# A change to a kernel

A Trainium2 kernel in Tile. Each change is traced through the code before it is run; then its result is given, and at the end why.

## The inputs

From the reference program:

~~~python
D_MODEL = 1024
BATCH = 1
SEQ = 256
DEPTH = 2
GRID_W = 64
CTX_LEN = 256
EPS = 1e-6
N_MOD = 6
ATTN_HEADS = 8
ATTN_KV_HEADS = 2
HEAD_DIM = 64
AXIS_DIM = HEAD_DIM // 2
ROPE_THETA = 10000.0
Q_BLOCK = 128
SSM_HEADS = 8
SSM_HEAD_DIM = 64
SSM_D_INNER = SSM_HEADS * SSM_HEAD_DIM
SSM_GROUPS = 2
SSM_STATE = 64
SSM_CONV_W = 3
SSM_CHUNK = 128
SSM_CONV_DIM = SSM_D_INNER + 2 * SSM_GROUPS * SSM_STATE
Q_DIM = ATTN_HEADS * HEAD_DIM
KV_DIM = ATTN_KV_HEADS * HEAD_DIM
IDX_K = Q_DIM
IDX_V = IDX_K + KV_DIM
IDX_Z = IDX_V + KV_DIM
IDX_XBC = IDX_Z + SSM_D_INNER
IDX_DT = IDX_XBC + SSM_CONV_DIM
IN_PROJ_DIM = IDX_DT + 2 * SSM_HEADS
MIX_OUT_DIM = Q_DIM + SSM_D_INNER
SC_CONV_W = 3
FFN_HIDDEN = -(-(8 * D_MODEL) // (3 * 256)) * 256
N_EVEN = (DEPTH + 1) // 2
N_ODD = DEPTH // 2
DEPTH_2 = 1
HG_HEADS = 4
HG_HEAD_DIM = 128
HG_WIDTH = HG_HEADS * HG_HEAD_DIM
DN_HEADS = 4
DN_HEAD_DIM = 128
DN_WIDTH = DN_HEADS * DN_HEAD_DIM
MIX_WIDTH = HG_WIDTH + DN_WIDTH
HG_CHUNK = 32
def setup_inputs(seed=0):
    out = dict(first_inputs(seed))
    for name, value in second_inputs(seed + 1).items():
        if name != "x":
            out[name + "_2"] = value
    return out
def setup_inputs(seed=0):
    import zlib
    import numpy as np
    out = dict(_drawn_inputs(seed))
    spreads = {}
    factors = {'ctx': 2.712,
     'hy_q_norm': 8.0,
     'hy_k_norm': 8.0,
     'hy_conv_b': 5.29,
     'hy_d_skip': 5.712,
     'hy_ssm_norm': 3.952,
     'ctx_2': 4.111,
     'c_ctx_2': 6.227,
     'norm1_w_2': 8.0,
     'norm2_w_2': 5.552,
     'hg_norm_w_2': 8.0,
     'dn_norm_w_2': 8.0,
     'b_group_2': 8.0,
     'b_expert_2': 53.019,
     'final_norm_w_2': 7.98}
    for name, (base, spread) in spreads.items():
        noise = np.random.default_rng([zlib.crc32(name.encode()), seed]).standard_normal(out[name].shape)
        drawn = base * np.exp(spread * noise) if base else spread * noise
        out[name] = jnp.asarray(drawn.astype(out[name].dtype))
    for name, factor in factors.items():
        out[name] = (out[name] * factor).astype(out[name].dtype)
    return out
~~~

## The kernel

This version passes the check below. Parts that the changes do not touch are left out, as marked.

~~~python
from contextlib import ExitStack
import numpy as np
import concourse.bass as bass
import concourse.tile as tile
from concourse import mybir
from concourse._compat import with_exitstack
F32 = mybir.dt.float32
F32R = mybir.dt.float32r
U32 = mybir.dt.uint32
I32 = mybir.dt.int32
AF = mybir.ActivationFunctionType
ALU = mybir.AluOpType
AX = mybir.AxisListType
PSUM = bass.MemoryType.PSUM
DRAM = bass.MemoryType.DRAM
P = 128
D = 1024
KT = D // P
EPS = 1e-6
_COLS = [
    ("c1", 8), ("c1c", 8), ("c2", 8), ("c2c", 8),
    ("nm0", 8), ("nm1", 8), ("nf0", 8), ("nf1", 8), ("n12", 8), ("n22", 8),
# ... lines 23 to 25 left out
_ROWS = [
# ... lines 27 to 29 left out
_CST = [
# ... lines 31 to 33 left out
def _offsets(spec):
    o, out = 0, {}
    for n, w in spec:
        out[n] = (o, w)
        o += w
    return out, o
_COFF, _CW = _offsets(_COLS)
_ROFF, _RW = _offsets(_ROWS)
_SOFF, _SW = _offsets(_CST)
_BIG = ["x", "ctx", "ctx_2", "ada_w", "ffn_w_gate", "ffn_w_up", "ffn_w_down", "hy_w_in", "hy_w_out",
        "sc_w_in", "sc_w_out", "w_mod_2", "w_in_2", "w_out_2", "w_gate_2", "w_up_2", "w_down_2"]
_SHAPES = {
# ... lines 46 to 55 left out
    def put(name, v):
        o, w = _SOFF[name]
        c[:, o:o + w] = np.asarray(v, np.float32).reshape(P, w)
# ... lines 59 to 88 left out
    def vec(v):
        return v.reshape(-1, P).T
    def mat(w):
        return w.reshape(KT, P, -1).transpose(1, 0, 2).reshape(P, -1)
# ... lines 93 to 119 left out
def tile_model(ctx: ExitStack, tc: tile.TileContext, aps: dict, out: bass.AP, dbg=None):
    nc = tc.nc
    stop = (dbg or {}).get("stop")
    cp = ctx.enter_context(tc.tile_pool(name="cp", bufs=1))
    ring = ctx.enter_context(tc.tile_pool(name="ring", bufs=1))
    sp = ctx.enter_context(tc.tile_pool(name="sp", bufs=2))
    dram = ctx.enter_context(tc.tile_pool(name="dram", bufs=1, space=DRAM))
    NRAW, NHL = 3, 3
    cols_sb = cp.tile([P, _CW], F32, name="cols_sb")
    rows_sb = cp.tile([P, _RW], F32, name="rows_sb")
    cst = cp.tile([P, _SW], F32, name="cst")
# ... lines 131 to 133 left out
    def col(n):
        o, w = _COFF[n]
        return cols_sb[:, o:o + w]
    def row(n):
        o, w = _ROFF[n]
        return rows_sb[:, o:o + w]
    def cs(n):
        o, w = _SOFF[n]
        return cst[:, o:o + w]
    ident, ones = cs("ident"), cs("ones")
# ... lines 144 to 146 left out
    def banks(**tags):
        pst.close()
        psum["pool"] = pst.enter_context(tc.tile_pool(name="ps" + "".join(tags), bufs=1, space=PSUM))
        psum["tags"] = tags
    banks(A=5, F=2, G=1)
    def bank(name="b", tag=None):
        t = tag or tagsel[0]
        return psum["pool"].tile([P, 512], F32, tag=t, name=name, bufs=psum["tags"][t])
    side = []
    rate = [1]
    def pool(name):
        return tc.tile_pool(name=name, bufs=1, side="right" if tagsel[0] == "F" else "left")
# ... lines 159 to 173 left out
    def drain():
        while side:
            pump()
    def mm(o, l, r, start=True, stop=True):
        nc.tensor.matmul(o, l, r, start=start, stop=stop)
    def mm3(o, l, r, start, stop):
        mm(o, l[0], r[0], start, False)
        mm(o, l[0], r[1], False, False)
        mm(o, l[1], r[0], False, stop)
    def f32(a):
        return a.bitcast(F32)
    cidx = [0]
    def evict(o, i):
        cidx[0] += 1
        if cidx[0] % 2:
            nc.scalar.copy(o, i)
        else:
            nc.vector.tensor_copy(o, i)
    def split_to(hi, lo, src):
        nc.scalar.copy(hi, src)
        nc.vector.tensor_sub(lo, src, f32(hi))
    def raw_tile(src, a, n):
        raw = ring.tile([P, 2048], F32, tag="raw", name="raw", bufs=NRAW)
        v = raw[:, :a * n].rearrange("p (a n) -> p a n", a=a)
        nc.sync.dma_start(v, src)
        return v
    def wsplit(raw, a, n):
        r = 1024 // n
        out = []
        for k0 in range(0, a, r):
            m = min(r, a - k0)
            hi = ring.tile([P, 1024], F32R, tag="whi", name="whi", bufs=NHL)
            lo = ring.tile([P, 1024], F32R, tag="wlo", name="wlo", bufs=NHL)
            hi = hi[:, :m * n].rearrange("p (a n) -> p a n", a=m)
            lo = lo[:, :m * n].rearrange("p (a n) -> p a n", a=m)
            split_to(hi, lo, raw[:, k0:k0 + m, :])
            out += [(hi[:, k, :], lo[:, k, :]) for k in range(m)]
        return out
    def wtile(src, a, n):
        r = wsplit(raw_tile(src, a, n), a, n)
        pump(rate[0])
        return r
    def wsrc(w, k0, nk, c0, n):
        return w[k0 * P:(k0 + nk) * P, c0:c0 + n].rearrange("(a p) n -> p a n", p=P)
    negh = cp.tile([P, 64], F32, name="negh")
    nc.gpsimd.memset(negh, -0.5)
    def rsq(o, i, scale, eps, shape=None):
        nc.gpsimd.tensor_scalar(o, i, scale, eps, op0=ALU.mult, op1=ALU.add)
        n = 1
        for s in o.shape[1:]:
            n *= s
        e = negh[:o.shape[0], :n]
        if len(o.shape) == 3:
            e = e.rearrange("p (a b) -> p a b", a=o.shape[1])
        nc.gpsimd.tensor_tensor(o, o, e, op=ALU.pow)
    csil = {}
    for s, (a, b) in (("1", ("c1", "c1c")), ("2", ("c2", "c2c"))):
        t = cp.tile([P, KT, 32], F32, name="csil" + s)
        nc.gpsimd.memset(t, 0.0)
        nc.scalar.activation(t[:, :, 0], col(a), AF.Silu)
        nc.scalar.activation(t[:, :, 1], col(b), AF.Silu)
        csil[s] = t
    MATS = [(aps["ada_w"][0], "1"), (aps["ada_w"][1], "1"), (aps["w_mod_2"], "2")]
    def run(g):
        try:
            while True:
                next(g)
        except StopIteration as e:
            return e.value
    def gemv(m, s):
        w, cn = MATS[m]
        o = bank("gv", "G")
        bs = sp.tile([4, 512], F32, tag="gvb", name="gvb", bufs=1)
        nc.gpsimd.dma_start(bs, aps["bias"][m, s])
        for kt in range(KT):
            raw = ring.tile([P, 2048], F32, tag="raw", name="raw", bufs=NRAW)
            nc.sync.dma_start(raw, w[kt * P:(kt + 1) * P, s * 2048:(s + 1) * 2048])
            for g in range(4):
                mm(o[32 * g:32 * g + 32, :], csil[cn][:, kt, :], raw[:, g * 512:(g + 1) * 512], kt == 0, False)
            yield
        for g in range(4):
            mm(o[32 * g:32 * g + 32, :], cs("sel")[:4, g * 32:(g + 1) * 32], bs, False, True)
        r = sp.tile([P, 512], F32, tag="gvr", name="gvr", bufs=1)
        nc.scalar.copy(r, o)
        return r
    def gv_cols(r, nr, name):
        t = bank()
        for j in range(4):
            nc.tensor.transpose(t[:, j * P:(j + 1) * P], r[:, j * P:(j + 1) * P], ident)
        v = t.rearrange("p (j g r) -> p r g j", j=4, g=4)
        outs = []
        for i in range(nr):
            c = cp.tile([P, 4, 4], F32, name=f"{name}_{i}")
            nc.vector.tensor_copy(c, v[:, i])
            outs.append(c.rearrange("p g j -> p (g j)"))
        return outs
    def gv_row(r, half, name):
        d = dram.tile([2, 512], F32, name=name + "_d")
        nc.gpsimd.dma_start(d, r[64 * half:64 * half + 33:32, :])
        return d
    def bc_row(d, gp):
        b = gp.tile([P, D], F32, name="gbc")
        nc.gpsimd.dma_start(b, d.rearrange("a b -> (a b)").unsqueeze(0).to_broadcast([P, D]))
        return b
    MOD = {}
    def need(k):
        while k not in MOD:
            pump()
        return MOD[k]
    def mods(m, parts):
        for i in parts:
            r = yield from gemv(m, i)
            if i == 0:
                MOD[f"c1_{m}"] = gv_cols(r, 1 if m == 1 else 2, f"ma{m}")
            elif i == 1:
                MOD[f"g1_{m}"] = gv_row(r, 0, f"g1_{m}")
                MOD[f"sh2_{m}"] = gv_cols(r, 1, f"mb{m}")[0][:, 8:16]
            else:
                MOD[f"sc2_{m}"] = gv_cols(r, 1, f"mc{m}")[0][:, 0:8]
                MOD[f"g2_{m}"] = gv_row(r, 1, f"g2_{m}")
    def acol(sc, nw, name):
        a = cp.tile([P, 8], F32, name=name)
        nc.vector.scalar_tensor_tensor(a, sc, 1.0, nw, op0=ALU.add, op1=ALU.mult)
        return a
    def rstd_of(x, np_):
        jk = np_.tile([P, D], F32, tag="junk", name="junk", bufs=1)
        ss = sp.tile([P, 1], F32, tag="ss", name="ss", bufs=4)
        nc.scalar.activation(jk, x, AF.Square, accum_out=ss)
        rs = sp.tile([P, 1], F32, tag="rs", name="rs", bufs=4)
        rsq(rs, ss, 1.0 / D, EPS)
        return rs
    def norm_mod(*args, **kw):
        run(norm_steps(*args, **kw))
    def norm_steps(xs, a, sh, hi, lo, off, src=None, xsplit=None):
        with pool("nrm") as np_:
            xn = []
            for b in range(2):
                n = np_.tile([P, D], F32, tag="xn", name="xn", bufs=2)
# ... lines 312 to 321 left out
            for k in range(KT):
# ... lines 323 to 325 left out
                h = np_.tile([P, 256], F32, tag="hf", name="hf", bufs=3)
# ... lines 327 to 331 left out
    X = [cp.tile([P, D], F32, name=f"x{b}") for b in range(2)]
    for b in range(2):
        nc.gpsimd.dma_start(X[b], aps["x"][b * P:(b + 1) * P, :])
    def residual(b, n, o, g, tp):
        t = tp.tile([P, 512], F32, tag="rt", name="rt", bufs=2)
        nc.vector.tensor_mul(t, o, g[:, n * 512:(n + 1) * 512])
        nc.vector.tensor_add(X[b][:, n * 512:(n + 1) * 512], X[b][:, n * 512:(n + 1) * 512], t)
    def out_proj(w, lh, ll, gd, first=None):
        with tc.tile_pool(name="op", bufs=1) as op:
# ... lines 341 to 351 left out
    def dump(name, ap):
        if dbg is not None and name in dbg:
            nc.gpsimd.dma_start(dbg[name], ap)
    def hybrid(begin):
        w = aps["hy_w_in"]
        with ExitStack() as stack:
            hp = stack.enter_context(tc.tile_pool(name="hy", bufs=1))
            proj = ExitStack()
            hh = proj.enter_context(tc.tile_pool(name="hyh", bufs=1))
            hi = hh.tile([P, KT, 512], F32R, name="h_hi")
            lo = hh.tile([P, KT, 512], F32R, name="h_lo")
            with tc.tile_pool(name="nrm0", bufs=1) as np_:
                xT = np_.tile([P, KT, 512], F32, name="xT")
                for s in range(2):
                    xn = []
                    for b in range(2):
                        n = np_.tile([P, D], F32, tag="xn", name="xn", bufs=4)
# ... lines 369 to 390 left out
            hs = proj.enter_context(tc.tile_pool(name="hys", bufs=1))
            sds = stack.enter_context(ExitStack())
            sd = sds.enter_context(tc.tile_pool(name="ssd", bufs=1, side="right"))
            xbc = [sd.tile([P, 512], F32, name=f"xbc{f}") for f in range(6)]
            def conv(f, o):
                cw = col("hcw").rearrange("p (f j) -> p f j", f=6)
                t = hs.tile([P, 512], F32, tag="rp", name="cv", bufs=3)
                nc.scalar.activation(t, o, AF.Identity, bias=col("hcb")[:, f:f + 1], scale=cw[:, f, 1:2])
                t2 = t.rearrange("p (s t) -> p s t", s=2)
                o2 = o.rearrange("p (s t) -> p s t", s=2)
                nc.vector.scalar_tensor_tensor(t2[:, :, 1:], o2[:, :, :255], cw[:, f, 0:1], t2[:, :, 1:],
                                               op0=ALU.mult, op1=ALU.add)
                nc.vector.scalar_tensor_tensor(t2[:, :, :255], o2[:, :, 1:], cw[:, f, 2:3], t2[:, :, :255],
                                               op0=ALU.mult, op1=ALU.add)
                nc.scalar.activation(xbc[f], t, AF.Silu)
            dwh = hs.tile([P, KT * 16], F32R, name="dwh")
            dwl = hs.tile([P, KT * 16], F32R, name="dwl")
# ... lines 408 to 412 left out
            dtT = sd.tile([16, 512], F32, name="dtT")
# ... lines 414 to 426 left out
            rope_c = hp.tile([P, 2, 2, 64], F32, name="rope_c")
            rope_s = hp.tile([P, 2, 2, 64], F32, name="rope_s")
# ... lines 429 to 435 left out
            gy = hp.tile([P, 4, 256], F32, name="gy")
            side.append(ssd(sd, xbc, dtT, gy))
            def rope(x, nh, i, b, dst):
                c = rope_c[:, i, b, :].unsqueeze(1).to_broadcast([P, nh, 64])
                s = rope_s[:, i, b, :].unsqueeze(1).to_broadcast([P, nh, 64])
                t = hs.tile([P, 512], F32, tag="rp", name="rp", bufs=3)
                t = t[:, :nh * 64].rearrange("p (h d) -> p h d", h=nh)
                nc.vector.tensor_mul(dst, x, c)
                nc.vector.tensor_mul(t[:, :, 0::2], x[:, :, 1::2], s[:, :, 0::2])
                nc.vector.tensor_mul(t[:, :, 1::2], x[:, :, 0::2], s[:, :, 1::2])
                nc.vector.tensor_add(dst, dst, t)
            v_sb = hp.tile([P, 4, P], F32, name="v_sb")
            kd = [hp.tile([P, 512], F32, name=f"kd{j}") for j in range(2)]
# ... lines 449 to 456 left out
            for b in range(4):
# ... lines 458 to 460 left out
                sq = hs.tile([P, 512], F32, tag="rp", name="sq", bufs=3)[:, :P].rearrange("p (h d) -> p h d", h=2)
                nc.scalar.activation(sq, kp, AF.Square)
                ss = hs.tile([P, 2], F32, tag="kss", name="kss", bufs=2)
                nc.vector.tensor_reduce(ss, sq, axis=AX.X, op=ALU.add)
                rk = hs.tile([P, 2], F32, tag="krs", name="krs", bufs=2)
                rsq(rk, ss, 1.0 / 64, EPS)
                kn = hs.tile([P, 2, 64], F32, tag="kn", name="kn", bufs=2)
                nc.vector.tensor_mul(kn, kp, rk.unsqueeze(2).to_broadcast([P, 2, 64]))
                k2 = hs.tile([P, 2, 2, 64], F32, tag="k2", name="k2", bufs=2)
# ... lines 470 to 480 left out
            qT = hp.tile([P, 4, 256], F32, name="qT")
            rq = hp.tile([P, 2, 8], F32, name="rq")
# ... lines 483 to 490 left out
            for b in range(2):
                qp = o[b].rearrange("p (h d) -> p h d", h=8)
                sq = hs.tile([P, 8, 64], F32, tag="rp", name="sq", bufs=3)
                nc.scalar.activation(sq, qp, AF.Square)
                ss = hs.tile([P, 8], F32, tag="qss", name="qss", bufs=2)
# ... lines 496 to 498 left out
                qr = hs.tile([P, 8, 64], F32, tag="qr", name="qr", bufs=2)
# ... lines 500 to 506 left out
            zs = hp.tile([P, 4, 256], F32, name="zs")
# ... lines 508 to 520 left out
            h2 = stack.enter_context(tc.tile_pool(name="h2", bufs=1))
            mt_hi = h2.tile([P, KT, 256], F32R, name="mt_hi")
            mt_lo = h2.tile([P, KT, 256], F32R, name="mt_lo")
            at = stack.enter_context(tc.tile_pool(name="at", bufs=1))
            def step(n):
                pump(n)
                if not side and not started:
                    sds.close()
                    started.append(True)
                    begin()
            started = []
            for b in range(2):
                po = bank("pv")
                for kv in range(2):
                    pt = at.tile([P, 4, 4, P], F32, tag="pt", name="pt", bufs=2)
                    for g in range(4):
# ... lines 537 to 540 left out
                        nb = at.tile([P, 1], F32, tag="nb", name="nb", bufs=4)
                        nc.vector.tensor_reduce(nb, s, axis=AX.X, op=ALU.max)
                        nc.vector.tensor_scalar(nb, nb, rq[:, b, h:h + 1], -1.0, op0=ALU.mult, op1=ALU.mult)
                        e = at.tile([P, 512], F32, tag="e", name="e", bufs=2)
                        l = at.tile([P, 1], F32, tag="l", name="l", bufs=4)
# ... lines 546 to 569 left out
            ss = hp.tile([P, 4], F32, name="gss")
# ... lines 571 to 582 left out
            def first(n):
                raw = ring.tile([P, 2048], F32, tag="raw", name="raw", bufs=NRAW)
                rv = raw.rearrange("p (a n) -> p a n", a=4)
                for kv in range(2):
                    nc.sync.dma_start(rv[64 * kv:64 * kv + 64],
                                      wo[kv * 256:(kv + 1) * 256, n * 512:(n + 1) * 512]
                                      .rearrange("(g d) n -> d g n", d=64))
                return wsplit(rv, 4, 512)
            out_proj(wo, mt_hi, mt_lo, need("g1_0"), first)
    def ssd(hp, xbc, dtT, gy):
# ... lines 593 to 595 left out
        x = hp.tile([P, 4, 16], F32, name="dtx")
        nc.vector.tensor_add(x, t[:, :64].rearrange("p (b c) -> p b c", b=4),
                             row("dtb").unsqueeze(1).to_broadcast([P, 4, 16]))
        dt = hp.tile([P, 4, 16], F32, name="dt")
        softplus(dt, x, hp, "dt")
        na = hp.tile([P, 16], F32, name="na")
        nc.scalar.activation(na, row("alog"), AF.Exp)
        da = hp.tile([P, 4, 16], F32, name="da")
# ... lines 604 to 618 left out
        cum = hp.tile([P, 4, 16], F32, name="cum")
        nc.vector.tensor_copy(cum, cv[:, 0])
        dec = hp.tile([P, 4, 16], F32, name="dec")
# ... lines 622 to 624 left out
        xt = hp.tile([P, 4, 512], F32, name="xt")
        bt = hp.tile([P, 4, P], F32, name="bt")
# ... lines 627 to 631 left out
        cb = hp.tile([P, 2, 2, P], F32, name="cb")
# ... lines 633 to 644 left out
        def states(dr, blks):
            o = bank("st")
            for i, b in enumerate(blks):
                xw = hp.tile([P, 8, 64], F32, tag="xw", name="xw", bufs=2)
                nc.vector.tensor_mul(xw, xt[:, b, :].rearrange("p (h d) -> p h d", h=8),
                                     dec[:, b, dr * 8:(dr + 1) * 8].unsqueeze(2).to_broadcast([P, 8, 64]))
                for g in range(2):
                    mm(o[64 * g:64 * g + 64, :256], bt[:, b, g * 64:(g + 1) * 64],
                       xw[:, 4 * g:4 * g + 4, :].rearrange("p h d -> p (h d)"), i == 0, i == len(blks) - 1)
            return o[:, :256].rearrange("p (h d) -> p h d", h=4)
        S = {}
        for dr in range(2):
            s0 = hp.tile([P, 4, 64], F32, name=f"s0_{dr}")
# ... lines 658 to 660 left out
        for dr in range(2):
            s1 = hp.tile([P, 4, 64], F32, name=f"s1_{dr}")
# ... lines 663 to 666 left out
        E = {}
        for j in range(4):
            G = {}
            for dr in range(2):
                e = hp.tile([P, 256], F32, tag=f"e{dr}", name="e", bufs=2)
                E[dr] = e
                for i in range(2):
# ... lines 674 to 678 left out
                    g = hp.tile([P, 2, P], F32, tag=f"g{dr}{i}", name="g", bufs=1)
# ... lines 680 to 691 left out
            for i in range(2):
# ... lines 693 to 696 left out
                for b in range(2):
                    m = hp.tile([P, P], F32, tag="mf", name="mf", bufs=2)
                    m2 = hp.tile([P, P], F32, tag="mb", name="mb", bufs=2)
# ... lines 700 to 713 left out
    def softplus(o, x, pool, name):
        t = pool.tile(list(x.shape), F32, name=name + "_sp")
        nc.scalar.activation(t, x, AF.Abs)
        nc.scalar.activation(t, t, AF.Exp, scale=-1.0)
        nc.scalar.activation(t, t, AF.Ln, bias=1.0)
        nc.vector.scalar_tensor_tensor(o, x, 0.0, t, op0=ALU.max, op1=ALU.add)
    def ffn(i, a, sh):
        wg, wu, wd = aps["ffn_w_gate"][i], aps["ffn_w_up"][i], aps["ffn_w_down"][i]
        with tc.tile_pool(name=f"ff{i}", bufs=1) as fp:
            hi = fp.tile([P, KT, 256], F32R, name="f_hi")
            lo = fp.tile([P, KT, 256], F32R, name="f_lo")
            norm_mod(X, a, sh, hi, lo, 0)
            with tc.tile_pool(name=f"fg{i}", bufs=1) as gp:
                ac = [gp.tile([P, D], F32, name=f"ac{b}") for b in range(2)]
# ... lines 728 to 748 left out
                for ci, (c0, n) in enumerate(chunks):
                    sl = []
                    for w in (wg, wu):
# ... lines 752 to 760 left out
                        for b in range(2):
                            if w is wg:
                                t = gp.tile([P, 512], F32, tag=f"sl{b}", name="sl", bufs=1)
# ... lines 764 to 769 left out
                    th = gp.tile([P, 4, 256], F32R, tag="th", name="th", bufs=2)
                    tl = gp.tile([P, 4, 256], F32R, tag="tl", name="tl", bufs=2)
# ... lines 772 to 779 left out
    def shortconv(a, sh, g1):
        w = aps["sc_w_in"]
        cw = col("scw").rearrange("p (f j) -> p f j", f=8)
        with tc.tile_pool(name="sc", bufs=1) as sc:
            hi = sc.tile([P, KT, 256], F32R, name="s_hi")
            lo = sc.tile([P, KT, 256], F32R, name="s_lo")
            mh = sc.tile([P, KT, 256], F32R, name="s_mh")
            ml = sc.tile([P, KT, 256], F32R, name="s_ml")
            norm_mod(X, a, sh, hi, lo, 0)
            for fg in range(4):
# ... lines 790 to 799 left out
                p = sc.tile([P, 2, 256], F32, tag="p", name="p", bufs=2)
                y = sc.tile([P, 2, 256], F32, tag="y", name="y", bufs=2)
# ... lines 802 to 815 left out
    def final(i):
        with tc.tile_pool(name=f"fn{i}", bufs=1) as fp:
            w = fp.tile([P, D], F32, name="fnw")
            nc.gpsimd.dma_start(w, aps["fn"][i:i + 1, :].to_broadcast([P, D]))
            for b in range(2):
                rs = rstd_of(X[b], fp)
                nc.vector.scalar_tensor_tensor(X[b], X[b], rs, w, op0=ALU.mult, op1=ALU.mult)
    def proj_tok(w, c0, hi, lo):
        o = [bank() for _ in range(2)]
        for k0 in (0, 4):
            wt = wtile(wsrc(w, k0, 4, c0, 512), 4, 512)
            for k in range(4):
                for b in range(2):
                    mm3(o[b], (hi[:, k0 + k, b * P:(b + 1) * P], lo[:, k0 + k, b * P:(b + 1) * P]), wt[k],
                        k0 + k == 0, k0 + k == KT - 1)
            yield
        return o
    def proj_T(w, c0, hi, lo):
        o = [bank() for _ in range(2)]
        for k0 in (0, 4):
            wt = wtile(wsrc(w, k0, 4, c0, 512), 4, 512)
            for k in range(4):
                for f in range(4):
                    mm3(o[f // 2][:, (f % 2) * 256:(f % 2 + 1) * 256],
                        (wt[k][0][:, f * P:(f + 1) * P], wt[k][1][:, f * P:(f + 1) * P]),
                        (hi[:, k0 + k, :], lo[:, k0 + k, :]),
                        k0 + k == 0 and f % 2 == 0, k0 + k == KT - 1 and f % 2 == 1)
            yield
        return [q.rearrange("p (f t) -> p f t", f=2) for q in o]
    def log_forget(f, lf, kf):
        nc.scalar.activation(lf, f, AF.Abs)
        nc.scalar.activation(lf, lf, AF.Exp, scale=-1.0)
        nc.scalar.activation(lf, lf, AF.Ln, bias=1.0)
        nc.vector.scalar_tensor_tensor(kf, f, 0.0, lf, op0=ALU.max, op1=ALU.add)
        nc.vector.scalar_tensor_tensor(lf, f, 0.0, lf, op0=ALU.min, op1=ALU.subtract)
        nc.scalar.activation(kf, kf, AF.Exp, scale=-1.0)
    def flat(t):
        return t.rearrange("p a b -> p (a b)")
    def hg_ctx(hi, lo, S):
        w = aps["w_in_2"]
        with pool("hgc") as hp:
            v = [hp.tile([P, 512], F32, name=f"v{b}") for b in range(2)]
# ... lines 858 to 860 left out
            for dr in range(2):
                lf = [hp.tile([P, 512], F32, tag=f"lf{b}", name="lf", bufs=1) for b in range(2)]
                kf = [hp.tile([P, 512], F32, tag=f"kf{b}", name="kf", bufs=1) for b in range(2)]
# ... lines 864 to 867 left out
                for b in range(2):
# ... lines 869 to 873 left out
                    e = hp.tile([P, 512], F32, tag="scr", name="e", bufs=2)
# ... lines 875 to 884 left out
    def hg_tiles(hp):
        def big(n):
            return hp.tile([P, 4, 256], F32, name=n)
        A, K = [[big(f"{n}{d}") for d in range(2)] for n in "AK"]
        v = [hp.tile([P, 512], F32, name=f"hv{b}") for b in range(2)]
        g = [hp.tile([P, 4, P], F32, name=f"hg{b}") for b in range(2)]
        return A, K, big("hq"), v, g
    def hg_raw(hi, lo, raw):
        w = aps["w_in_2"]
        A, K, q = raw[:3]
        for dr in range(2):
            o = yield from proj_T(w, 1536 + 512 * dr, hi, lo)
            for i in range(2):
                log_forget(flat(o[i]), flat(A[dr][:, 2 * i:2 * i + 2, :]), flat(K[dr][:, 2 * i:2 * i + 2, :]))
        o = yield from proj_T(w, 0, hi, lo)
        for i in range(2):
            nc.scalar.activation(q[:, 2 * i:2 * i + 2, :], o[i], AF.Silu)
    def hg_rest(hi, lo, raw):
        w = aps["w_in_2"]
        v, g = raw[3:]
        o = yield from proj_tok(w, 512, hi, lo)
        for b in range(2):
            nc.scalar.copy(v[b], o[b])
        o = yield from proj_tok(w, 1024, hi, lo)
        for b in range(2):
            nc.scalar.activation(flat(g[b]), o[b], AF.Silu)
            nc.gpsimd.tensor_mul(g[b], g[b], row("hgn").unsqueeze(1).to_broadcast([P, 4, P]))
    def hg_core(A, K, q, v, g, S, mh, ml, res):
        with tc.tile_pool(name="hgl", bufs=1) as hp:
            def big(n):
                return hp.tile([P, 4, 256], F32, tag=n, name=n, bufs=1)
            B = [big(f"B{d}") for d in range(2)]
            for dr in range(2):
                nc.gpsimd.memset(B[dr], 0.0)
            at = [hp.tile([P, 4, P], F32, name=f"at{c}") for c in range(2)]
            ax = [B[c][:, :, :P] for c in range(2)]
            def scores(kk, qq, cross=False):
                out = []
                for c in range(2):
                    o = bank("hs", "H")
                    for h in range(4):
                        s0 = ((1 - c) if cross else c) * P
                        mm(o[:, h * P:(h + 1) * P], kk[:, h, s0:s0 + P], qq[:, h, c * P:(c + 1) * P])
                    out.append(o.rearrange("p (h t) -> p h t", h=4))
                return out
# ... lines 930 to 935 left out
                def halves(t):
                    t = flat(t).rearrange("p (n s m) -> p n s m", s=2, m=m)
                    return t[:, :, 0, :], t[:, :, 1, :]
# ... lines 939 to 978 left out
    def head_norm(o, g, pre, sq, mh, ml, k0, c):
# ... lines 980 to 982 left out
        ss = sp.tile([P, 4], F32, tag="hns", name="hns", bufs=2)
# ... lines 984 to 992 left out
    def dn_conv(i, hi, lo, lat, res, dp, hp):
        cw = col("dcw").rearrange("p (f j) -> p f j", f=12)
        r = dp.tile([P, 4, 256], F32, tag="q" if i == 0 else "big", name=f"qkv{i}", bufs=1 if i == 0 else 2)
        po = yield from proj_T(aps["w_in_2"], 2560 + 512 * i, hi, lo)
        for j, o in enumerate(po):
            y = hp.tile([P, 2, 256], F32, tag="scr", name="cv", bufs=2)
            for f in range(2):
                c = cw[:, 4 * i + 2 * j + f, :]
                nc.scalar.activation(y[:, f, :], o[:, f, :], AF.Copy, scale=c[:, 4:5])
                if lat:
                    yv = y[:, f, :].rearrange("p (r c) -> p r c", r=4)
                    ov = o[:, f, :].rearrange("p (r c) -> p r c", r=4)
                else:
                    yv, ov = y[:, f:f + 1, :], o[:, f:f + 1, :]
                nr, ncl = yv.shape[1:]
                for a in range(3):
                    for b in range(3):
                        dr, dc = a - 1, b - 1
                        if (dr, dc) == (0, 0) or (dr != 0 and not lat):
                            continue
                        r0, r1 = max(0, -dr), nr - max(0, dr)
                        c0, c1 = max(0, -dc), ncl - max(0, dc)
                        yy = yv[:, r0:r1, c0:c1]
                        nc.vector.scalar_tensor_tensor(
                            yy, ov[:, r0 + dr:r1 + dr, c0 + dc:c1 + dc], c[:, 3 * a + b:3 * a + b + 1], yy,
                            op0=ALU.mult, op1=ALU.add)
            nc.scalar.activation(r[:, 2 * j:2 * j + 2, :], y, AF.Silu)
        res["qkv"[i]] = r
    def dn_gates(hi, lo, res, dp, hp):
        wh = hp.tile([P, KT * 16], F32R, name="abh")
        wl = hp.tile([P, KT * 16], F32R, name="abl")
        split_to(wh, wl, col("abw"))
        o = bank("abT")
        for k in range(KT):
            mm3(o[:16, :256], (wh[:, k * 16:(k + 1) * 16], wl[:, k * 16:(k + 1) * 16]),
                (hi[:, k, :], lo[:, k, :]), k == 0, k == KT - 1)
        abT = dp.tile([16, 256], F32, name="abT")
        nc.scalar.copy(abT, o[:16, :256])
        res["ab"] = abT
    def dn_core(res, S, lat, dp, both):
        def wait(k):
            while k not in res:
                yield "idle"
        with pool("dn") as hp:
# ... lines 1037 to 1041 left out
            x = hp.tile([P, 2, 16], F32, name="gx")
            nc.vector.tensor_scalar(x[:, :, :8], tv[:, :, :8], -1.0, None, op0=ALU.mult)
            nc.vector.tensor_add(x[:, :, 8:], tv[:, :, 8:], row("ddtb").unsqueeze(1).to_broadcast([P, 2, 8]))
            sx = hp.tile([P, 2, 16], F32, name="gsx")
            softplus(sx, x, hp, "gs")
            be = hp.tile([P, 2, 8], F32, name="be")
            nc.scalar.activation(be, sx[:, :, :8], AF.Exp, scale=-1.0)
            na = hp.tile([P, 8], F32, name="na")
            nc.scalar.activation(na, row("dalog"), AF.Exp)
            la = hp.tile([P, 2, 8], F32, name="la")
# ... lines 1052 to 1061 left out
            dec = hp.tile([P, 3, 2, 8], F32, name="dec")
            nc.scalar.activation(dec, cv, AF.Exp)
            nbe = hp.tile([P, 2, 8], F32, name="nbe")
            nc.vector.tensor_scalar(nbe, be, -1.0, None, op0=ALU.mult)
            def sc(name):
                return hp.tile([P, 4, P], F32, tag="s", name=name, bufs=3)
            def bc(v):
                return v.unsqueeze(2).to_broadcast([P, 4, P])
            yield from wait("k")
            knT = hp.tile([P, 4, 256], F32, tag="kv", name="knT", bufs=1)
            V, KN = {}, {}
            for c in range(2):
# ... lines 1074 to 1080 left out
                ss = hp.tile([P, 4], F32, tag="kss", name="kss", bufs=2)
                nc.vector.tensor_reduce(ss, sq, axis=AX.X, op=ALU.add)
                rsq(ss, ss, 1.0, EPS)
                KN[c] = hp.tile([P, 4, P], F32, name=f"kn{c}")
# ... lines 1085 to 1091 left out
            if lat:
# ... lines 1093 to 1099 left out
                rq = hp.tile([P, 8], F32, name="rq2")
# ... lines 1101 to 1104 left out
            Y, AT, WT, A, Q = {}, {}, {}, {}, {}
            def decays(gx, c, dr):
                lb = sc("lb")
                for h in range(4):
                    n = dr * 4 + h
                    nc.gpsimd.tensor_scalar(lb[:, h, :], cs(("ls", "us")[dr]), la[:, c, n:n + 1], None, op0=ALU.mult)
                rb = bank("rb")
                for h in range(4):
                    mm(rb[:, h * P:(h + 1) * P], lb[:, h, :], cs(("ui", "li")[dr]))
                nc.scalar.activation(flat(gx), rb, AF.Exp)
            def setup(c):
                tk = slice(c * P, (c + 1) * P)
                G = {}
# ... lines 1118 to 1124 left out
                for dr in range(2):
                    a = hp.tile([P, 4, P], F32, tag="a", name="a", bufs=4 if both else 2)
# ... lines 1127 to 1132 left out
                    y = hp.tile([P, 4, P], F32, name=f"Y{c}{dr}")
# ... lines 1134 to 1137 left out
                    Q[c, dr] = hp.tile([P, 4, P], F32, tag="Q", name="Q", bufs=4 if both else 2)
                    nc.gpsimd.memset(Q[c, dr], 0.0)
                    yield
            def attention(c):
                tk = slice(c * P, (c + 1) * P)
                kp = bank("qk")
                for h in range(4):
                    mm(kp[:, h * P:(h + 1) * P], knT[:, h, tk], res["q"][:, h, tk])
                for dr in range(2):
                    gx = AT[c, dr] = hp.tile([P, 4, P], F32, tag="aQ"[c], name="att", bufs=4 if both else 2)
                    decays(gx, c, dr)
                    nc.vector.tensor_mul(flat(gx), flat(gx), kp)
                    nc.gpsimd.tensor_mul(gx, gx, cs(("ui", "li")[dr]).unsqueeze(1).to_broadcast([P, 4, P]))
                    yield
            def half(t, m, i):
                return t.rearrange("p h (n s m) -> p h n s m", s=2, m=m)[:, :, :, i, :]
            def join(cs_, lv):
                m = 1 << lv
                gs = [(c, dr) for c in cs_ for dr in range(2)]
                T = {}
                for g in gs:
                    T[g] = hp.tile([P, 4, P], F32, tag="T", name="T", bufs=4 if both else 2)
                    if m <= 32:
                        nc.vector.transpose(flat(T[g]), flat(Y[g]))
                    else:
                        t = bank()
                        for h in range(4):
                            nc.tensor.transpose(t[:, h * P:(h + 1) * P], Y[g][:, h, :], ident)
                        nc.scalar.copy(half(T[g], m, g[1]), half(t.rearrange("p (h t) -> p h t", h=4), m, g[1]))
                yield
                for g in gs:
                    qp = bank("qp")
                    for h in range(4):
                        mm(qp[:, h * 64:(h + 1) * 64], A[g][:, h, :], half(T[g][:, h:h + 1, :], m, g[1]))
                    nc.scalar.copy(half(Q[g], m, g[1]), qp[:, :256].rearrange("p (h n m) -> p h n m", h=4, m=m))
                yield
                for g in gs:
                    dy = bank("dy")
                    for h in range(4):
                        mm(dy[:, h * 64:(h + 1) * 64], Q[g][:, h, :], half(Y[g][:, h:h + 1, :], m, 1 - g[1]))
                    msk = cs("xm")[:, lv * P:(lv + 1) * P].bitcast(U32).unsqueeze(1).to_broadcast([P, 4, P])
                    nc.vector.copy_predicated(half(Y[g], m, 1 - g[1]), half(msk, m, 1 - g[1]),
                                              dy[:, :256].rearrange("p (h n m) -> p h n m", h=4, m=m))
                yield
            def weights(c):
                wt = dp.tile([P, 8, P], F32, tag="big", name="wT", bufs=2)
                WT[c] = wt
                for dr in (0, 1) if lat else (1 - c,):
                    kb = sc("kb")
                    nc.vector.tensor_mul(kb, KN[c], bc(dec[:, 0, c, dr * 4:dr * 4 + 4]))
                    t = bank("wT")
                    for h in range(4):
                        mm(t[:, h * P:(h + 1) * P], kb[:, h, :], Y[c, dr][:, h, :])
                    nc.scalar.activation(flat(wt[:, 4 * dr:4 * dr + 4, :]), t, AF.Copy, scale=-1.0)
                    yield
            for cc in ((0, 1),) if both else ((0,), (1,)):
# ... lines 1194 to 1201 left out
            vt = hp.tile([P, 8, P], F32, tag="kv", name="vt", bufs=1)
# ... lines 1203 to 1210 left out
            O = {}
            for step in range(2):
                for dr in range(2):
# ... lines 1214 to 1222 left out
                    for h in range(4):
                        e = slice(h * P, (h + 1) * P)
                        mm(vp[:, e], Y[c, dr][:, h, :], V[c][:, h, :], True, zero)
                        if not zero:
                            mm(vp[:, e], WT[c][:, 4 * dr + h, :], S[:, dr, h, :], False, True)
                    vn = sc("vn")
                    nc.vector.tensor_mul(vn, vp.rearrange("p (h e) -> p h e", h=4), bc(be[:, c, n]))
                    yield
                    if lat:
                        qs = bank("qs")
                        for h in range(4):
                            mm(qs[:, h * P:(h + 1) * P], res["q"][:, h, tk], S[:, dr, h, :])
                        if step == 0:
                            O[c] = hp.tile([P, 4, P], F32, tag="T", name="o", bufs=4 if both else 2)
                            nc.vector.tensor_mul(O[c], qs.rearrange("p (h e) -> p h e", h=4), bc(dec[:, 0, c, n]))
                        else:
                            for h in range(4):
                                nc.vector.scalar_tensor_tensor(O[c][:, h, :], qs[:, h * P:(h + 1) * P],
# ... lines 1241 to 1243 left out
                        for h in range(4):
                            mm(po[:, h * P:(h + 1) * P], AT[c, dr][:, h, :], vn[:, h, :])
                        nc.vector.tensor_add(flat(O[c]), flat(O[c]), po)
                        yield
                        if step == 1:
                            continue
                    su = bank("su")
                    for h in range(4):
# ... lines 1252 to 1265 left out
    def mixer2_ctx(Shg, Sdn, a, sh):
        with pool("m2c") as dp:
            res = {}
            with pool("m2ch") as hp:
                hi = hp.tile([P, KT, 256], F32R, name="c_hi")
                lo = hp.tile([P, KT, 256], F32R, name="c_lo")
                yield from norm_steps(None, a, sh, hi, lo, 0, src=aps["ctx_2"])
                yield from hg_ctx(hi, lo, Shg)
                with pool("m2cs") as sp_:
                    dn_gates(hi, lo, res, dp, sp_)
                    for i in (1, 2):
                        yield from dn_conv(i, hi, lo, False, res, dp, sp_)
            yield from dn_core(res, Sdn, False, dp, False)
    def mixer2(Shg, Sdn, a, sh):
        w = aps["w_in_2"]
        with tc.tile_pool(name="m2", bufs=1) as mp, tc.tile_pool(name="m2d", bufs=1, side="right") as dp:
            zg = [dp.tile([P, 4, P], F32, name=f"zg{b}") for b in range(2)]
            hi = mp.tile([P, KT, 256], F32R, name="l_hi")
            lo = mp.tile([P, KT, 256], F32R, name="l_lo")
            norm_mod(X, a, sh, hi, lo, 0)
            res = {}
            with tc.tile_pool(name="hgr", bufs=1) as rp:
                with tc.tile_pool(name="m2s", bufs=1) as hv:
                    run(dn_conv(1, hi, lo, True, res, dp, hv))
                    dn_gates(hi, lo, res, dp, hv)
                    side.append(dn_core(res, Sdn, True, dp, False))
                    rate[0] = 2
                    run(dn_conv(0, hi, lo, True, res, dp, hv))
                    raw = hg_tiles(rp)
                    run(hg_raw(hi, lo, raw))
                    run(dn_conv(2, hi, lo, True, res, dp, hv))
                side.append(hg_core(*raw, Shg, hi, lo, res))
                rate[0] = 3
                run(hg_rest(hi, lo, raw))
                po = run(proj_tok(w, 4096, hi, lo))
                for b, o in enumerate(po):
                    nc.scalar.activation(flat(zg[b]), o, AF.Silu)
                    nc.gpsimd.tensor_mul(zg[b], zg[b], row("dnn").unsqueeze(1).to_broadcast([P, 4, P]))
                res["zg"] = zg
                res["done"] = hi, lo
                drain()
            dump("d_mh", f32(hi).rearrange("p k t -> p (k t)"))
            dump("d_ml", f32(lo).rearrange("p k t -> p (k t)"))
            out_proj(aps["w_out_2"], hi, lo, MOD["g1_2"])
    def route(lg, rp):
        def small(n, name):
            return rp.tile([P, 2, n], F32, name=name)
        def b4(v):
            return v.to_broadcast([P, 2, 4])
        iota4 = cs("iota")[:, :4].unsqueeze(1).to_broadcast([P, 2, 4])
        def first_max(v, name):
            m, oh, c, i = small(1, name + "m"), small(4, name + "o"), small(4, name + "c"), small(1, name + "i")
            nc.vector.tensor_reduce(m[:, :, 0], v, axis=AX.X, op=ALU.max)
            nc.vector.tensor_tensor(oh, v, b4(m), op=ALU.is_equal)
            nc.vector.scalar_tensor_tensor(c, oh, -1024.0, iota4, op0=ALU.mult, op1=ALU.add)
            nc.vector.tensor_reduce(i[:, :, 0], c, axis=AX.X, op=ALU.min)
            nc.vector.tensor_tensor(oh, c, b4(i), op=ALU.is_equal)
            return m, oh
# ... lines 1324 to 1332 left out
        tm = rp.tile([P, 2, 4, 4], F32, name="tm")
# ... lines 1334 to 1360 left out
    def moe(a, sh, gd):
        with tc.tile_pool(name="moe", bufs=1) as mp:
            g2 = bc_row(gd, mp)
            xs = [(mp.tile([P, D], F32R, name=f"xh{b}"), mp.tile([P, D], F32R, name=f"xl{b}")) for b in range(2)]
            pos = [mp.tile([P, 2, 16], F32, name=f"pos{i}") for i in range(2)]
            cnt = mp.tile([P, 1], I32, name="cnt")
            with tc.tile_pool(name="rt", bufs=1) as rp:
                hi = rp.tile([P, KT, 256], F32R, name="r_hi")
                lo = rp.tile([P, KT, 256], F32R, name="r_lo")
                norm_mod(X, a, sh, hi, lo, 0, xsplit=xs)
                wh = rp.tile([P, KT * 20], F32R, name="rwh")
                wl = rp.tile([P, KT * 20], F32R, name="rwl")
# ... lines 1373 to 1377 left out
                lT = rp.tile([20, 256], F32, name="lT")
# ... lines 1379 to 1382 left out
                lg = rp.tile([P, 2, 20], F32, name="lg")
# ... lines 1384 to 1386 left out
                gate = mp.tile([P, 2, 16], F32, name="gates")
# ... lines 1388 to 1398 left out
                cm = rp.tile([P, 1], F32, name="cm")
# ... lines 1400 to 1405 left out
    def experts(p, xs, pos, gate, a, sh, g2):
        with tc.tile_pool(name=f"ex{p}", bufs=1) as mp:
# ... lines 1408 to 1410 left out
            def gather(pr):
                ohs = []
                for b in range(2):
                    oh = mp.tile([P, 2, P], F32R, tag=f"oh{b}", name="oh", bufs=2)
# ... lines 1415 to 1418 left out
                xh = mp.tile([P, KT, 256], F32R, tag="xgh", name="xgh", bufs=2)
                xl = mp.tile([P, KT, 256], F32R, tag="xgl", name="xgl", bufs=2)
                for k2 in range(KT // 2):
# ... lines 1422 to 1428 left out
                    h = mp.tile([P, 2, 256], F32, tag="xgf", name="xgf", bufs=2)
# ... lines 1430 to 1438 left out
                ohT = mp.tile([P, 2, 256], F32R, tag="ohT", name="ohT", bufs=2)
# ... lines 1440 to 1444 left out
                gs = mp.tile([P, 2], F32, tag="gs", name="gs", bufs=2)
                nc.vector.tensor_copy(gs, t[:, :2])
                return xh, xl, ohT, gs
            def down(e, th, tl, ohT, gs):
                i = e % 2
                for nh in range(2):
# ... lines 1451 to 1454 left out
                    yh = mp.tile([P, 512], F32R, tag="yh", name="yh", bufs=2)
                    yl = mp.tile([P, 512], F32R, tag="yl", name="yl", bufs=2)
# ... lines 1457 to 1461 left out
            for e in range(16):
# ... lines 1463 to 1465 left out
                sl = mp.tile([P, 512], F32, tag="sl", name="sl", bufs=2)
# ... lines 1467 to 1480 left out
                th = mp.tile([P, 4, P], F32R, tag="th", name="th", bufs=2)
                tl = mp.tile([P, 4, P], F32R, tag="tl", name="tl", bufs=2)
# ... lines 1483 to 1490 left out
    def stopped(s):
        if stop != s:
            return False
        drain()
        for b in range(2):
            nc.sync.dma_start(out[b * P:(b + 1) * P, :], X[b])
        return True
    def gemvs():
        yield from mods(0, (1, 2))
        if stop != "hy":
            yield from mods(2, (0,))
            yield from mods(1, (0, 1, 2))
            yield from mods(2, (1, 2))
    def context(S):
        while "c1_2" not in MOD:
            yield "idle"
        c = MOD["c1_2"][1]
        yield from mixer2_ctx(*S, acol(c[:, 8:16], col("n12"), "a2c"), c[:, 0:8])
    states = ctx.enter_context(ExitStack())
    S = []
    def begin():
        sp_ = states.enter_context(tc.tile_pool(name="states", bufs=1, side="right"))
        S.extend(sp_.tile([P, 2, 4, P], F32, name=n) for n in ("Shg", "Sdn"))
        side.append(gemvs())
        if stop not in ("hy", "ffn0", "sc", "ffn1", "fn1"):
            side.append(context(S))
        rate[0] = 2
    hybrid(begin)
# ... lines 1519 to 1532 left out
    banks(A=4, F=2, H=2)
# ... lines 1534 to 1538 left out
    if stopped("mx2"):
        return
    states.close()
    banks(A=4, U=2, F=2)
    moe(acol(MOD["sc2_2"], col("n22"), "a2m"), MOD["sh2_2"], MOD["g2_2"])
# ... lines 1544 to 1546 left out
def _build(nc, packed, dbg=None):
    args = {n: nc.dram_tensor(f"in_{n}_dram", a.shape, F32, kind="ExternalInput").ap() for n, a in packed.items()}
    o = nc.dram_tensor("out_0_dram", (256, D), F32, kind="ExternalOutput").ap()
    with tile.TileContext(nc) as tc:
        tile_model(tc, args, o, dbg)
def kernel(**inputs):
    import concourse.bacc as _bacc
    from concourse.bass_utils import run_bass_kernel_spmd as _run
    packed = _pack(inputs)
    nc = _bacc.Bacc("TRN2", target_bir_lowering=False, num_devices=1)
    _build(nc, packed)
    r = _run(nc, [{f"in_{n}_dram": a for n, a in packed.items()}], core_ids=[0])
    return r.results[0]["out_0_dram"].reshape(1, 256, D)
~~~

## The check

Each version is built for the chip and then run in the instruction-level simulator with its race detector on. The run must end, and the outputs must be finite and agree with the reference within bounds. A version can fail by a data race, a semaphore race, a deadlock, NaN or inf, wrong values, a read of memory that it has not written, or a refusal by the build. The simulator fills memory that was never written with NaN and refuses most reads of bytes that still belong to an earlier tile. Tile gives a tile its slot at its first write; tiles of one tag take their slots in the order in which the code first writes them, while other ready work may be reordered; a deadlock over slots is found when the kernel is built.

## Change 1, to the kernel above

~~~diff
--- before.py
+++ after.py
@@ -226,9 +226,14 @@
         if len(o.shape) == 3:
             e = e.rearrange("p (a b) -> p a b", a=o.shape[1])
         nc.gpsimd.tensor_tensor(o, o, e, op=ALU.pow)
+    states = ctx.enter_context(ExitStack())
+    stp = states.enter_context(tc.tile_pool(name="states", bufs=1, side="right"))
+    S = [stp.tile([P, 2, 4, P], F32, name=n) for n in ("Shg", "Sdn")]
+    gvs = ctx.enter_context(ExitStack())
+    gvp = gvs.enter_context(tc.tile_pool(name="gv", bufs=1, side="right"))
     csil = {}
     for s, (a, b) in (("1", ("c1", "c1c")), ("2", ("c2", "c2c"))):
-        t = cp.tile([P, KT, 32], F32, name="csil" + s)
+        t = gvp.tile([P, KT, 32], F32, name="csil" + s)
         nc.gpsimd.memset(t, 0.0)
         nc.scalar.activation(t[:, :, 0], col(a), AF.Silu)
         nc.scalar.activation(t[:, :, 1], col(b), AF.Silu)
@@ -243,7 +248,7 @@
     def gemv(m, s):
         w, cn = MATS[m]
         o = bank("gv", "G")
-        bs = sp.tile([4, 512], F32, tag="gvb", name="gvb", bufs=1)
+        bs = gvp.tile([4, 512], F32, tag="gvb", name="gvb", bufs=1)
         nc.gpsimd.dma_start(bs, aps["bias"][m, s])
         for kt in range(KT):
             raw = ring.tile([P, 2048], F32, tag="raw", name="raw", bufs=NRAW)
@@ -253,7 +258,7 @@
             yield
         for g in range(4):
             mm(o[32 * g:32 * g + 32, :], cs("sel")[:4, g * 32:(g + 1) * 32], bs, False, True)
-        r = sp.tile([P, 512], F32, tag="gvr", name="gvr", bufs=1)
+        r = gvp.tile([P, 512], F32, tag="gvr", name="gvr", bufs=1)
         nc.scalar.copy(r, o)
         return r
     def gv_cols(r, nr, name):
@@ -1154,23 +1159,26 @@
             def join(cs_, lv):
                 m = 1 << lv
                 gs = [(c, dr) for c in cs_ for dr in range(2)]
-                T = {}
-                for g in gs:
-                    T[g] = hp.tile([P, 4, P], F32, tag="T", name="T", bufs=4 if both else 2)
-                    if m <= 32:
-                        nc.vector.transpose(flat(T[g]), flat(Y[g]))
-                    else:
-                        t = bank()
+                for c in cs_:
+                    T = {}
+                    for g in gs:
+                        if g[0] != c:
+                            continue
+                        T[g] = hp.tile([P, 4, P], F32, tag="T", name="T", bufs=2)
+                        if m <= 32:
+                            nc.vector.transpose(flat(T[g]), flat(Y[g]))
+                        else:
+                            t = bank()
+                            for h in range(4):
+                                nc.tensor.transpose(t[:, h * P:(h + 1) * P], Y[g][:, h, :], ident)
+                            nc.scalar.copy(half(T[g], m, g[1]), half(t.rearrange("p (h t) -> p h t", h=4), m, g[1]))
+                    yield
+                    for g in T:
+                        qp = bank("qp")
                         for h in range(4):
-                            nc.tensor.transpose(t[:, h * P:(h + 1) * P], Y[g][:, h, :], ident)
-                        nc.scalar.copy(half(T[g], m, g[1]), half(t.rearrange("p (h t) -> p h t", h=4), m, g[1]))
-                yield
-                for g in gs:
-                    qp = bank("qp")
-                    for h in range(4):
-                        mm(qp[:, h * 64:(h + 1) * 64], A[g][:, h, :], half(T[g][:, h:h + 1, :], m, g[1]))
-                    nc.scalar.copy(half(Q[g], m, g[1]), qp[:, :256].rearrange("p (h n m) -> p h n m", h=4, m=m))
-                yield
+                            mm(qp[:, h * 64:(h + 1) * 64], A[g][:, h, :], half(T[g][:, h:h + 1, :], m, g[1]))
+                        nc.scalar.copy(half(Q[g], m, g[1]), qp[:, :256].rearrange("p (h n m) -> p h n m", h=4, m=m))
+                    yield
                 for g in gs:
                     dy = bank("dy")
                     for h in range(4):
@@ -1233,7 +1241,7 @@
                         for h in range(4):
                             mm(qs[:, h * P:(h + 1) * P], res["q"][:, h, tk], S[:, dr, h, :])
                         if step == 0:
-                            O[c] = hp.tile([P, 4, P], F32, tag="T", name="o", bufs=4 if both else 2)
+                            O[c] = hp.tile([P, 4, P], F32, tag="T", name="o", bufs=2)
                             nc.vector.tensor_mul(O[c], qs.rearrange("p (h e) -> p h e", h=4), bc(dec[:, 0, c, n]))
                         else:
                             for h in range(4):
@@ -1288,7 +1296,7 @@
                 with tc.tile_pool(name="m2s", bufs=1) as hv:
                     run(dn_conv(1, hi, lo, True, res, dp, hv))
                     dn_gates(hi, lo, res, dp, hv)
-                    side.append(dn_core(res, Sdn, True, dp, False))
+                    side.append(dn_core(res, Sdn, True, dp, True))
                     rate[0] = 2
                     run(dn_conv(0, hi, lo, True, res, dp, hv))
                     raw = hg_tiles(rp)
@@ -1506,11 +1514,7 @@
             yield "idle"
         c = MOD["c1_2"][1]
         yield from mixer2_ctx(*S, acol(c[:, 8:16], col("n12"), "a2c"), c[:, 0:8])
-    states = ctx.enter_context(ExitStack())
-    S = []
     def begin():
-        sp_ = states.enter_context(tc.tile_pool(name="states", bufs=1, side="right"))
-        S.extend(sp_.tile([P, 2, 4, P], F32, name=n) for n in ("Shg", "Sdn"))
         side.append(gemvs())
         if stop not in ("hy", "ffn0", "sc", "ffn1", "fn1"):
             side.append(context(S))
@@ -1530,6 +1534,7 @@
     if stopped("ffn1"):
         return
     drain()
+    gvs.close()
     banks(A=4, F=2, H=2)
     final(0)
     if stopped("fn1"):
@@ -1547,7 +1552,7 @@
 def _build(nc, packed, dbg=None):
     args = {n: nc.dram_tensor(f"in_{n}_dram", a.shape, F32, kind="ExternalInput").ap() for n, a in packed.items()}
     o = nc.dram_tensor("out_0_dram", (256, D), F32, kind="ExternalOutput").ap()
-    with tile.TileContext(nc) as tc:
+    with tile.TileContext(nc, schedule_with_timeline_sim=True) as tc:
         tile_model(tc, args, o, dbg)
 def kernel(**inputs):
     import concourse.bacc as _bacc
~~~

### Trace

1. The hunks in order.
- Hunk 1: opens pool `states` (tiles `Shg`, `Sdn`, each [128,2,4,128] F32) and pool `gv`, both `side="right"`, at the top of `tile_model`. `csil1` and `csil2` move from `cp` to `gvp`.
- Hunks 2 and 3: `gvb` [4,512] and `gvr` [128,512] move from `sp` to `gvp`, bufs=1 as before.
- Hunk 4: `join` does the transpose and the `qp` matmuls chunk by chunk. Tag `T` gets bufs=2. The `dy` loop is untouched.
- Hunk 5: `O[c]` on tag `T` gets bufs=2.
- Hunk 6: the latent `dn_core` gets `both=True`. Tags `a` and `Q` get 4 slots and the loop becomes `cc = (0, 1)`.
- Hunk 7: `states` and `S` leave `begin()`.
- Hunk 8: `gvs.close()` after `drain()`, before `final(0)`.
- Hunk 9: `schedule_with_timeline_sim=True`.

2. Pool nesting on the right side. `states` opens, then `gv`, then `ssd` inside `hybrid`, which `sds.close()` ends. The context stream opens `m2c`, `m2ch`, `nrm`, `hgc`, `m2cs` and `dn` through `pool()`. The `drain()` before `gvs.close()` runs `side` to empty, so those pools are closed by then. `gv` closes above `states`. `m2d` and the latent `dn` open and close inside `mixer2`, and `states.close()` follows. Is `S` still the pair that `context(S)` unpacks? It is a list of two tiles, so `mixer2_ctx(*S, ...)` binds as before. The nesting is last in, first out.

3. Is a `gv` tile read after `gvs.close()`? `gemv` is the only printed reader of `csil` and `bs`. `r` is read by `gv_cols`, which copies into `cp` tiles, and by `gv_row`, which copies into a `dram` tile. `MOD` holds only those copies. `gemvs()` sits in `side`, and `while side: pump()` exhausts it before the close. Nothing in `MOD` points into `gv`.

4. Space in the hybrid phase. Each state tile is 2·4·128·4 = 4096 bytes per partition, 8192 for the pair. A tile takes its slot at its first write, but pool `states` now lies under `ssd` on the right side for the whole of `hybrid`. Pool `gv` is 1024 + 1024 + 2048 + 2048 = 6144 bytes, moved out of `cp` and `sp`, so it adds nothing. The net growth is up to 8192 bytes while `ssd` is open. The printed tiles during the projection:
- `ring`: 3·8192 + 6·4096 = 49152.
- `X` 8192, `gv` 6144, `states` 8192.
- `hyh`: 2·16384 = 32768.
- `hys`: `rp` 6144, `dwh`/`dwl` 1024, `kn` 1024, `k2` 2048, `qr` 4096, about 14600 with the small tags.
- `ssd`: `xbc` 12288, `dtT` 2048, `xt` 8192, `bt` 2048, `cb` 2048, `xw` 4096, `s0`/`s1` 4096, `e` 4096, `g` 4096, `mf`/`mb` 2048, about 46700 with the small tiles.
- `hy`: rope 2048, `gy` 4096, `v_sb` 2048, `kd` 4096, `qT` 4096, `zs` 4096, about 20600.

The sum is about 186300 bytes. The Trainium skill, "SBUF — State Buffer", gives about 208 KiB usable, 212992 bytes. That leaves about 26600 bytes for `cols_sb`, `rows_sb`, `cst` and unprinted tiles. The widths of `_COLS`, `_ROWS` and `_CST` are left out, so the total cannot be formed. The printed lines show no overflow here.

5. Space in `mixer2`. `both=True` adds two `a` slots and two `Q` slots, 4·2048 = 8192 bytes. `T` stays at 2 slots, as it was with `both=False`. The closed `gv` gives back 6144 bytes. The net growth is 2048 bytes. The printed tiles at the peak:
- `ring` 49152, `X` 8192, `states` 8192.
- `m2` 16384.
- `m2d`: `zg` 4096, `q` 4096, `big` 8192, `abT` 1024, total 17408.
- `hgr`: five [4,256] tiles 20480, `v` 4096, `g` 4096, total 28672.
- `hgl`: 8192 + 4096 = 12288.
- `dn`: `s` 6144, `kv` 4096, `KN` 4096, `a` 8192, `Y` 8192, `Q` 8192, `T` 4096, about 44000.

The sum is about 184300 bytes, before the same unprinted constants and the rest of `hg_core`. This is near the figure of step 4, and it is undecided on the printed lines for the same reason.

6. `join((0,1), lv)` by hand, at lv=1 (m=2). For c=0, `T[0,0]` takes slot 0 and `T[0,1]` slot 1, both written by `nc.vector.transpose`. The `qp` matmuls read them with `A[0,*]`, and `nc.scalar.copy` writes half of `Q[0,*]`. For c=1, `T[1,0]` needs slot 0, which is released once the `qp` matmuls of (0,0) finish. Those are written earlier and depend on nothing later. `for g in T` covers only the current chunk, because `T = {}` is reset. The `dy` loop reads all four `Q` and `Y`. At lv=6 (m=64) the PE path writes only `half(T[g], m, g[1])`, and the matmul reads exactly that half. `Y[1,*]` is still unmodified when it is transposed, since `dy` comes after both chunks. Two `T` slots are enough.

7. Live counts on `a` and `Q` with `both=True`. `setup(0)` and `setup(1)` allocate four `a` and four `Q` tiles against bufs=4, all live through the last `join`. `attention(c)` uses `tag="aQ"[c]` with `bufs=4 if both else 2`, matching the setup lines. `AT[0,*]` are the fifth and sixth tiles on `a`, and `AT[1,*]` the fifth and sixth on `Q`. Each needs a slot freed by the last `qp` or `dy` matmul. The body of `for cc in ...` (lines 1194 to 1201) is left out, so the order of `attention` against `join` is not shown. With `both=False` the tags were equally full (2 of 2) during `join`, and `AT[0,*]` on `a` could only come after it. A per-chunk `attention` after the joins finds free slots under `both=True`.

8. Tag `big` (bufs=2, pool `m2d`) holds k (`qkv1`), v (`qkv2`), `WT[0]` and `WT[1]`, with `vt` on tag `kv` after `knT`. Does the merged loop move `weights` against `dn_conv(2)`? With `both=False` the sequence is setup and joins per chunk, and both `weights` calls come after them. With `both=True` both `weights` calls come after all joins, so `WT[0]` is written no earlier than before relative to the work of `dn_core`. `rate[0]` is unchanged in `mixer2`. The number of yields falls from six per level (two calls of three) to five, so the stream runs slightly further ahead of `dn_conv(2)`. `WT[1]` needs v consumed. Where the wait on v stands is in left-out lines, so no cycle follows from the printed code.

9. `O[c]` on tag `T`. At step 0 the two directions allocate `O[0]` and `O[1]`, two live tiles in two slots. The last `T` tiles were released by the last `qp` matmuls, which are written earlier. The bufs value agrees with the one in `join`, so the tag is declared consistently.

10. PSUM. No new tag appears. Each `qp`, `dy` and `t` bank is evacuated in the same loop trip that fills it, with no `yield` in between. The `dy` loop now takes four banks in a row, each released by its `copy_predicated`. Every `mm` in `join` has start and stop set on disjoint columns, so nothing accumulates there.

11. `schedule_with_timeline_sim=True`. The Trainium skill does not say what this option does. By its name it changes the scheduling order. The semaphores still come from the tracked tile dependencies, and the diff adds no raw synchronisation.

12. Weighing. No fault is certain on the printed lines. The possible faults, in the order they would be met:
- A refusal for space in the hybrid phase, from up to 8192 extra bytes.
- A refusal for space in `mixer2`, from 2048 extra bytes.
- A slot cycle on `big`, `a` or `Q` in the unprinted loop body.

The riskiest new access is the reuse of `T` slot 0 by `T[1,0]`. It is closed by `for g in T:` reading chunk 0's tiles before the next trip allocates. The forecast is a pass, with a refusal for space as the main alternative.

Verdict before the run: it passes the check (chance of passing: 57 in 100).

### Result

The version passed the check.

## Why change 1 passed

A near version deadlocked:

~~~text
DeadlockException: Deadlock detected!
Tile lb_9809 (needed by I-9810, InstTensorScalarPtr from kernel.py::1115) is waiting for a slot of tag 's' of pool 'dn' (bufs=3); all of that tag's slots are held by lb_9762, lb_9776, lb_9795.
Tile T_9601 (needed by I-9607, InstTensorCopy from kernel.py::1171) is waiting for a slot of tag 'T' (without tag= or offset=, a tile's tag is its name) of pool 'dn' (bufs=2); all of that tag's slots are held by T_9587, T_9594.
[cut]
~~~

From that version to this one:

~~~diff
--- before.py
+++ after.py
@@ -1160,21 +1160,24 @@
                 m = 1 << lv
                 gs = [(c, dr) for c in cs_ for dr in range(2)]
-                T = {}
-                for g in gs:
-                    T[g] = hp.tile([P, 4, P], F32, tag="T", name="T", bufs=2)
-                    if m <= 32:
-                        nc.vector.transpose(flat(T[g]), flat(Y[g]))
-                    else:
-                        t = bank()
+                for c in cs_:
+                    T = {}
+                    for g in gs:
+                        if g[0] != c:
+                            continue
+                        T[g] = hp.tile([P, 4, P], F32, tag="T", name="T", bufs=2)
+                        if m <= 32:
+                            nc.vector.transpose(flat(T[g]), flat(Y[g]))
+                        else:
+                            t = bank()
+                            for h in range(4):
+                                nc.tensor.transpose(t[:, h * P:(h + 1) * P], Y[g][:, h, :], ident)
+                            nc.scalar.copy(half(T[g], m, g[1]), half(t.rearrange("p (h t) -> p h t", h=4), m, g[1]))
+                    yield
+                    for g in T:
+                        qp = bank("qp")
                         for h in range(4):
-                            nc.tensor.transpose(t[:, h * P:(h + 1) * P], Y[g][:, h, :], ident)
-                        nc.scalar.copy(half(T[g], m, g[1]), half(t.rearrange("p (h t) -> p h t", h=4), m, g[1]))
-                yield
-                for g in gs:
-                    qp = bank("qp")
-                    for h in range(4):
-                        mm(qp[:, h * 64:(h + 1) * 64], A[g][:, h, :], half(T[g][:, h:h + 1, :], m, g[1]))
-                    nc.scalar.copy(half(Q[g], m, g[1]), qp[:, :256].rearrange("p (h n m) -> p h n m", h=4, m=m))
-                yield
+                            mm(qp[:, h * 64:(h + 1) * 64], A[g][:, h, :], half(T[g][:, h:h + 1, :], m, g[1]))
+                        nc.scalar.copy(half(Q[g], m, g[1]), qp[:, :256].rearrange("p (h n m) -> p h n m", h=4, m=m))
+                    yield
                 for g in gs:
                     dy = bank("dy")
~~~

The tightest place is tag `T` in pool `dn`. The latent call now passes `both=True`, so `gs` in `join` holds 2 chunks × 2 directions = 4 groups, while `T` has `bufs=2`. The lines that keep it right are `for c in cs_:` with `T = {}` and `if g[0] != c: continue`. Only two `T` tiles are written per trip, and `for g in T:` traces their `qp` matmuls before the next chunk writes its own pair. The rule comes from the code: a slot returns only after the tile's last reader, so when all of that tag's slots are held, that reader must not wait behind a later tile of the same tag that needs one of them.

The near version wrote all four `T` tiles in `for g in gs:` before any `qp` matmul. Its message shows `T_9601` waiting for tag `T`, held by `T_9587` and `T_9594`. The waiting writer is the `InstTensorCopy` from line 1171, which in that version is the `nc.scalar.copy(half(T[g], m, g[1]), ...)` of the `m > 32` branch. That copy holds its PSUM bank `t` while it waits, and the `qp` banks of the first two groups come later on the same PSUM tag, which likely closes the cycle; the message is cut before it names the pair. The wait of `lb_9809` on tag `s` is likely downstream. Tile found this while building, so no program came out.

In the earlier passing kernel `bufs=4 if both else 2` always equalled the number of groups.

On a chip. No chip run of this version is shown, and a pass in the simulator leaves that open.

The trace in hindsight. Step 6 decided it: two `T` tiles per chunk, read before the next pair is written. Step 10 stands: the four heads write 4·64 = 256 of 512 columns, disjoint as stated. Steps 4 and 5 left the space totals open because the widths of `_COLS`, `_ROWS` and `_CST` are left out. Steps 7 and 8 rested on the unprinted body of `for cc in ...`, and step 11 guessed from the option's name. The pass settles the space doubts and the slot doubts on `a`, `Q` and `big` for this build.

To carry over. When a change lowers a tag's `bufs` or merges loop trips so that more groups run together, count the tiles of that tag written before the first one's last reader is traced. Where that count exceeds `bufs`, the build deadlocks if those readers need a slot held by the work that is waiting for the tag.
